# A change to a kernel

A Trainium2 kernel in raw Bass. Each change is traced through the code before it is run; then its result is given, and at the end why.

## The inputs

From the reference program:

~~~python
D_MODEL = 1024
BATCH = 1
SEQ = 256
DEPTH = 1
N_META = 16
CHUNK = 64
N_PAD = CHUNK - N_META
GLA_HEADS = 4
GLA_DK = 128
GLA_DV = 256
GLA_KEY = GLA_HEADS * GLA_DK
GLA_VAL = GLA_HEADS * GLA_DV
GATE_RANK = 16
GATE_TAU = 16.0
SSM_WIDTH = D_MODEL
SSM_GROUP = 16
SSM_GROUPS = SSM_WIDTH // SSM_GROUP
SSM_STATE = 64
D_FF = 4 * D_MODEL
EPS = 1e-6
Q_END = GLA_KEY
K_END = Q_END + GLA_KEY
V_END = K_END + GLA_VAL
R_END = V_END + GLA_VAL
A_END = R_END + GATE_RANK
U_END = A_END + SSM_WIDTH
G1_END = U_END + D_MODEL
IN_WIDTH = G1_END + D_MODEL
MEM_LEN = 256
M_HEADS = 4
M_DV = D_MODEL // 8
M_DQK = M_DV // 2
M_CONV = 4
M_CHUNK = 64
A_HEADS = 8
A_KV_HEADS = 2
A_DH = 64
WINDOW = 128
A_BLOCK = 128
X_HEADS = 4
X_DH = D_MODEL // X_HEADS
P_HEADS = 8
P_NKEYS = 128
P_EXPERTS = P_NKEYS * P_NKEYS
P_KEY_DIM = 128
P_TOPK = 16
P_TOKEN_BLOCK = 128
P_IN = sum(IN_SIZES)
MIX_WIDTH = M_HEADS * M_DV + A_HEADS * A_DH
_drawn_inputs = setup_inputs
def setup_inputs(seed=0):
    out = dict(first_inputs(seed))
    for name, value in second_inputs(seed + 1).items():
        if name != "x":
            out[name + "_2"] = value
    return out
def setup_inputs(seed=0):
    import zlib
    import numpy as np
    out = dict(_drawn_inputs(seed))
    spreads = {}
    factors = {'a_re': 8.0,
     'b_re': 3.515,
     'b_im': 3.522,
     'c_re': 3.534,
     'c_im': 3.562,
     'b_glu': 4.306,
     'g_mix_2': 7.583,
     'conv_b_2': 8.0,
     'b_igate_2': 200.0,
     'g_mhead_2': 8.0,
     'sinks_2': 8.0,
     'g_cross_2': 8.0,
     'g_mem_2': 8.0,
     'g_ffn_2': 8.0,
     'w_pq_2': 6.686,
     'sub_keys1_2': 6.816,
     'sub_keys2_2': 6.85,
     'expert_down_2': 7.399,
     'expert_up_2': 6.68,
     'g_final_2': 23.064}
    for name, (base, spread) in spreads.items():
        noise = np.random.default_rng([zlib.crc32(name.encode()), seed]).standard_normal(out[name].shape)
        drawn = base * np.exp(spread * noise) if base else spread * noise
        out[name] = __import__('jax').numpy.asarray(drawn.astype(out[name].dtype))
    for name, factor in factors.items():
        out[name] = (out[name] * factor).astype(out[name].dtype)
    return out
~~~

## The kernel

This version passes the check below. Parts that the changes do not touch are left out, as marked.

~~~python
from contextlib import ExitStack
import numpy as np
import concourse.bass as bass
from concourse import mybir
F32 = mybir.dt.float32
I32 = mybir.dt.int32
U32 = mybir.dt.uint32
ALU = mybir.AluOpType
ACT = mybir.ActivationFunctionType
AX = mybir.AxisListType
P = 128
D = 1024
KT = D // P
EPS = 1e-6
SEQ, META = 256, 16
T1 = META + SEQ
T2 = SEQ
CW = 256
RING = 4
FF = 4 * D
GH, GDK, GDV, GCH = 4, 128, 256, 64
GSTART = [0] + [META + GCH * i for i in range(SEQ // GCH)]
TOK1 = [(0, META), (META, P), (META + P, P)]
SG, SN, SHG = 64, 64, 16
# ... lines 25 to 31 stand in the diff
XH, XD = 4, 256
PH, PK, PTOP, PEXP = 8, 128, 16, 128 * 128
STEPS = [([0, 1, 2, 3], [1, 3]), ([4, 5, 6, 7], [5, 6, 7]), ([8, 9, 10, 11], [9, 11]), ([12, 13, 14, 15], [13, 15])]
STEPS0 = [(rows, []) for rows, _ in STEPS[:3]] + STEPS[3:]
STEPS1 = STEPS[:3] + [([12, 13], []), ([14, 15], [])]
SLOT = {i: k for k, i in enumerate(i for _, turned in STEPS for i in turned)}
NT = len(SLOT)
SOON = [4, 5, 6, 9, 10, 11, 12, 0, 3]
MQK_SCALE = MQK ** -0.5
MAGIC = 1.5 * 2.0 ** 23
NEG = -1.0e30
MAXNEG = -3.0e38
COLS = {}
_n = 0
for _name, _w in [("g_mix_pre", 8), ("g_mix_post", 8), ("g_ffn_pre", 8), ("g_ffn_post", 8), ("b_gate", 4),
                  ("gla_norm_g", 8), ("d_skip", 8), ("b_glu", 16), ("g_mix_2", 8), ("conv_w_2", 16),
                  ("conv_b_2", 4), ("g_mhead_2", 4), ("g_cross_2", 8), ("g_mem_2", 8), ("g_ffn_2", 8),
                  ("b_igate_2", 1), ("b_fgate_2", 1), ("sinks_2", 8)]:
    COLS[_name] = (_n, _w)
    _n += _w
NCOLS = _n
STREAM = [("u", 4), ("qk", 4), ("v", 4), ("r", 4), ("zg", 4), ("zs", 4), ("w_glu", 8), ("w_o_gla", 4),
          ("w_out", 4), ("xk0", 2), ("w_ff1", 16), ("w_ff2", 16), ("xk1", 2), ("mqk_mo", 4),
          ("aq", 2), ("mv", 2), ("xva", 3), ("w_out_2", 4), ("xvb", 1), ("xq", 4), ("xo", 4), ("pq", 7)]
FIRST = {}
_n = 0
for _name, _w in STREAM:
    FIRST[_name] = _n
    _n += _w
NCHUNK = _n
def layout(x):
# ... lines 63 to 65 left out
    q, k, v, r, al, u, zg, zs = (w1[:, b[i]:b[i + 1]] for i in range(8))
# ... lines 67 to 75 left out
    g = {"u": u, "qk": np.concatenate([q, k], 1), "r": r, "zg": zg, "zs": zs, "v": v, "w_glu": x["w_glu"][0],
# ... lines 77 to 94 left out
    cre, cim = (x[n][0].reshape(ST, 2, SHG, SN) for n in ("c_re", "c_im"))
    def cmat(m):
        o = np.zeros((2, SN, ST, 2, SHG), np.float32)
        for i in range(2):
            o[i, :, :, i, :] = m[:, i].transpose(2, 0, 1)
        return o.reshape(P, ST, 2 * SHG)
# ... lines 101 to 106 left out
    out = {
        "xT": fm(h), "w": np.concatenate([chunks(g[n]) for n, _ in STREAM]), "cols": table,
        "a_re": x["a_re"].reshape(ST, P), "a_im": x["a_im"].reshape(ST, P), "log_step": x["log_step"].reshape(ST, 2),
# ... lines 110 to 121 left out
def build(nc, a):
# ... lines 123 to 127 left out
    ring = sb("ring", [P, RING, KT, CW])
    feat = sb("feat", [P, 10, 8, T1])
    H, XN, SQ, UU, YS, QK, RR, ZG, ZS, EX = (feat[:, i] for i in range(10))
    FFH = feat[:, 3:7].rearrange("p s k t -> p (s k) t")[:, :, 0:T2]
    XNB, UUB, YSB, QKB, RRB, ZGB, ZSB, EXB = (s[:, :, META:T1] for s in (XN, UU, YS, QK, RR, ZG, ZS, EX))
    ZSF, YSF = ZS[:, :, 0:T2], YS[:, :, 0:T2]
    VT = sb("VT", [P, 3, D])
    arena = sb("arena", [P, ARENA])
    cols = sb("cols", [P, NCOLS])
    ident = sb("ident", [P, P])
    ones = sb("ones", [P, P])
    cmask = sb("cmask", [P, P])
    rmask = sb("rmask", [P, GH * T1])
    epsc = sb("epsc", [P, 1])
    keep = sb("keep", [P, 1])
    RT = sb("RT", [P, 2, T1])
    walow = sb("walow", [P, KT, 32])
    wgu = sb("wgu", [P, GH * GDK])
    alow = sb("alow", [P, T1])
    TIME = sb("TIME", [P, T1])
    at = [0]
    def carve(shape):
        n = int(np.prod(shape))
        v = arena[:, at[0]:at[0] + n]
        at[0] += n
        assert at[0] <= ARENA, at[0]
        if len(shape) == 2:
            v = v.rearrange("p (a b) -> p a b", a=shape[0])
        if len(shape) == 3:
            v = v.rearrange("p (a b c) -> p a b c", a=shape[0], b=shape[1])
        return v
    COS = carve([2 * STAB, T1])
    SIN = carve([2 * STAB, T1])
    BD = [carve([8, P]) for _ in range(2)]
# ... lines 162 to 168 stand in the diff
    TURN, PROD = SQ[:, 0:4], SQ[:, 4:8]
    at[0] = 0
    GA, GB, GC, GE, GF, GI, GK = (carve([GH, T1]) for _ in range(7))
    GS = carve([4, GH, GDV])
    KST = carve([3, GH, GDK])
    SCT = carve([3, GH, P])
    prm = RR[0:ST].rearrange("p k t -> p (k t)")
    psD = ctx.enter_context(nc.psum_tensor("psD", [P, 4, 512], F32))
    psB = ctx.enter_context(nc.psum_tensor("psB", [P, 2, 512], F32))
    psY = ctx.enter_context(nc.psum_tensor("psY", [P, 512], F32))
    psN = ctx.enter_context(nc.psum_tensor("psN", [P, 512], F32))
    s_w = [sem(f"s_w{j}") for j in range(RING)]
    s_chunk = sem("s_chunk")
    s_dev = sem("s_dev")
    s_x = [sem(f"s_x{i}") for i in range(2)]
    s_sq0 = sem("s_sq0")
    s_half, s_hev = sem("s_half"), sem("s_hev")
    s_cols = sem("s_cols")
    s_small = sem("s_small")
    s_s5 = sem("s_s5")
    s_s5b = sem("s_s5b")
    s_s5c = sem("s_s5c")
    s_zero = sem("s_zero")
    s_const = sem("s_const")
    s_v = sem("s_v")
    s_p = sem("s_p")
    s_a = sem("s_a")
# ... lines 196 to 199 left out
    s_bu, s_p12, s_rot, s_scan, s_r1, s_r2, s_y, s_ye, s_gs, s_tab, s_kp, s_turn = (
        sem(n) for n in ("s_bu", "s_p12", "s_rot", "s_scan", "s_r1", "s_r2", "s_y", "s_ye", "s_gs", "s_tab", "s_kp",
# ... lines 202 to 254 left out
    def norm0_act():
# ... lines 256 to 260 left out
        nc.scalar.activation(RT[:, 0, 0:T1], psN[:, 0:T1], ACT.Sqrt, bias=epsc[:, 0:1], scale=1.0 / D).then_inc(s_rt, 1)
    def norm0_pe():
        for k in range(KT):
            if k % 4 == 0:
                nc.tensor.wait_ge(s_sq0, k // 4 + 1)
            mm = nc.tensor.matmul(psN[:, 0:T1], ones[:, :], SQ[:, k], start=(k == 0), stop=(k == KT - 1))
        mm.then_inc(s_ms, 1)
    def norm0_dve(link):
        nc.vector.wait_ge(s_cols, 16)
        nc.vector.wait_ge(s_rt, 1)
        link(nc.vector.reciprocal(RT[:, 1, 0:T1], RT[:, 0, 0:T1]))
        for k in range(KT):
            nc.vector.wait_ge(s_x[k // 4], 16)
            nc.vector.scalar_tensor_tensor(out=XN[:, k], in0=H[:, k], scalar=col("g_mix_pre", k), in1=RT[:, 1, 0:T1],
# ... lines 275 to 281 left out
    def postnorm_dve(i, y, first, per, gain, link, mark):
# ... lines 283 to 286 left out
        for j in range(5):
            if j < 4:
                nc.vector.wait_ge(s_dev, first + per * (j + 1))
# ... lines 290 to 297 left out
    def add_dve(name):
        for j in range(4):
            c, v = FIRST[name] + j, slice(2 * j, 2 * j + 2)
            nc.vector.wait_ge(s_chunk, c + 1)
            (nc.vector.tensor_tensor(H2[:, v], H2[:, v], psD[:, 2 * (c % 2):2 * (c % 2) + 2, 0:T2], ALU.add)
             .then_inc(s_dev, 1))
    def dense_pe(first, n, x, T, hook=None):
        def body(it):
            for j in range(RING):
                slot, b = (first + j) % RING, 2 * ((first + j) % 2)
                nc.tensor.wait_ge(s_w[slot], ((first + j) // RING + it + 1) * 16)
                if first + j >= 2:
                    nc.tensor.wait_ge(s_dev, first + j - 1 + RING * it)
# ... lines 311 to 318 left out
    def one_act(first, j, T, out):
        nc.scalar.wait_ge(s_chunk, first + j + 1)
        out(0, j, psD[:, 2 * (j % 2):2 * (j % 2) + 2, 0:T]).then_inc(s_dev, 1)
    def dense_act(first, n, T, out):
        def body(it):
            for j in range(RING):
                b = 2 * ((first + j) % 2)
                nc.scalar.wait_ge(s_chunk, first + j + 1 + RING * it)
                out(it, j, psD[:, b:b + 2, 0:T]).then_inc(s_dev, 1)
# ... lines 328 to 334 left out
    BR, BI = (s[:, 0:4].rearrange("p k t -> p (k t)")[:, 0:8 * P].rearrange("p (q n) -> p q n", q=8) for s in (ZG, ZS))
    spare = ZG[0:ST, 4:8].rearrange("p k t -> p (k t)")
    EN, ER, EQ, QC, PHI, PHH, PHL, T2_ = (spare[:, i * P:(i + 1) * P] for i in range(8))
    def s5_param_dve(link):
# ... lines 339 to 357 left out
        dtb = DT.unsqueeze(2).to_broadcast([ST, 2, SN])
# ... lines 359 to 400 left out
        nc.vector.tensor_copy(LT[:, :, :].rearrange("p a j -> p (a j)"), psN[:, 0:4 * ST]).then_inc(s_ltc, 1)
        nc.vector.wait_ge(s_s5b, 32)
        for half in range(2):
# ... lines 404 to 411 left out
            for dst, (x1, x2), op in ((BD[0], (BR, BI), ALU.subtract), (BD[1], (BI, BR), ALU.add)):
# ... lines 413 to 415 left out
                if dst is BD[0]:
# ... lines 417 to 419 left out
    def s5_lam_pe():
        nc.tensor.wait_ge(s_lam, 1)
        nc.tensor.wait_ge(s_const, 1)
        for i, v in enumerate((MAG, PHI, PHH, PHL)):
            mm = nc.tensor.transpose(psN[:, i * ST:(i + 1) * ST], v, ident[0:ST, 0:ST])
        mm.then_inc(s_lt, 1)
    def s5_expand_pe(half):
# ... lines 427 to 430 left out
        for i in range(4):
            mm = nc.tensor.matmul(psB[:, i // 2, (i % 2) * 256:(i % 2) * 256 + 256],
                                  SEL[0:ST, 4 * half + i, :], FRI, start=True, stop=True)
# ... lines 434 to 448 left out
            ins = nc.vector.scalar_tensor_tensor(out=TURN[:, i], in0=TIME[:, :], scalar=LT[:, 3, j:j + 1], in1=TURN[:, i],
                                                 op0=ALU.mult, op1=ALU.subtract)
        link(ins)
        nc.vector.tensor_scalar(TURN, TURN, 0.5, -0.5, ALU.min, ALU.max).then_inc(s_turn, 1)
    def s5_table_act(g, link):
        nc.scalar.wait_ge(s_turn, g + 1)
        if g >= 2:
            nc.scalar.wait_ge(s_r1, (g - 1) * STAB)
            nc.scalar.wait_ge(s_r2, (g - 1) * STAB)
        link(nc.scalar.activation(PROD, TURN, ACT.Sin, scale=float(np.pi)))
        nc.scalar.activation(half(SIN, g), TURN, ACT.Sin, scale=float(2 * np.pi))
        link(nc.scalar.activation(PROD, PROD, ACT.Square))
        nc.scalar.activation(half(COS, g), PROD, ACT.Identity, scale=-2.0, bias=1.0).then_inc(s_tab, 1)
        nc.scalar.wait_ge(s_tab, g + 1)
    BUB = [psD[:, 2:4, 0:T1], psB[:, :, 0:T1]]
    def s5_bu(p):
        if p == 0:
            nc.tensor.wait_ge(s_bd, 2)
            nc.tensor.wait_ge(s_dev, FIRST["u"] + 2)
        else:
            nc.tensor.wait_ge(s_p12, 2 * p)
        if p % 4 == 0 and p >= 8:
            nc.tensor.wait_ge(s_dev, FIRST["u"] + p // 4 + 1)
        for c in range(2):
            for i in range(2):
                q, r = (2 * p + i) // 4, (2 * p + i) % 4
                mm = nc.tensor.matmul(BUB[i][:, c], BD[c][32 * r:32 * r + 32, q, :], UU[32 * r:32 * r + 32, q],
# ... lines 476 to 498 stand in the diff
        def rotate_in(j):
            nc.vector.wait_ge(s_bu, j + 1)
            nc.vector.wait_ge(s_tab, j // STAB + 1)
            if j >= 1:
                nc.vector.wait_ge(s_rot, j)
            nc.vector.tensor_tensor(P1, BUB[j % 2], bc(COS, j), ALU.mult)
            nc.vector.tensor_tensor(P2, BUB[j % 2], bc(SIN, j), ALU.mult).then_inc(s_p12, 1)
        def scan(j):
            nc.vector.wait_ge(s_rot, j + 1)
            if j >= 1:
                nc.vector.wait_ge(s_r1, j)
                nc.vector.wait_ge(s_r2, j)
            for c in range(2):
                m = LT[:, 0, j:j + 1].to_broadcast([P, T1])
# ... lines 513 to 521 stand in the diff
                                           op0=ALU.mult, op1=ALU.add).then_inc(s_ye, 1)
        for j in range(ST + 1):
            if j < ST:
                rotate_in(j)
            if j:
                scan(j - 1)
            if j == 1 or j in range(STAB, ST - STAB, STAB):
                s5_turns_dve(j // STAB + 1, link)
            if j >= 8 and j % 4 == 0:
                skip(j // 4 - 2)
        skip(ST // 4 - 1)
# ... lines 533 to 541 stand in the diff
            if j >= 2:
                nc.gpsimd.wait_ge(s_scan, j - 1)
            nc.gpsimd.tensor_tensor(WW[b][:, 0], P1[:, 0], P2[:, 1], ALU.add)
            nc.gpsimd.tensor_tensor(WW[b][:, 1], P1[:, 1], P2[:, 0], ALU.subtract).then_inc(s_rot, 1)
            if j:
                back(j - 1)
        back(ST - 1)
    LZ, LB = EX[:, 0:4], EX[:, 4:8]
    flat = lambda v: v.rearrange("p h t -> p (h t)")
    def gate_low_pe():
        nc.tensor.wait_ge(s_small, 32)
        for k in range(KT):
            r = 32 * (k % 4)
            mm = nc.tensor.matmul(psY[r:r + 32, 0:T1], walow[:, k, :], XN[:, k], start=(k < 4), stop=(k >= 4),
                                  tile_position=(0, r), skip_group_check=True)
        mm.then_inc(s_al, 1)
    def gate_up_pe(h):
        if h >= 2:
            nc.tensor.wait_ge(s_gzc, h - 1)
        (nc.tensor.matmul((psY, psN)[h % 2][:, 0:T1], wgu[:, h * P:(h + 1) * P], alow[:, :], start=True, stop=True)
         .then_inc(s_gz, 1))
    def gate_low_act():
        nc.scalar.wait_ge(s_al, 1)
        nc.scalar.activation(alow[:, :], psY[:, 0:T1], ACT.Identity).then_inc(s_alc, 1)
    def gate_up_act(h):
        nc.scalar.wait_ge(s_gz, h + 1)
        (nc.scalar.activation(LZ[:, h], (psY, psN)[h % 2][:, 0:T1], ACT.Identity, bias=col("b_gate", h))
         .then_inc(s_gzc, 1))
# ... lines 570 to 583 left out
    def gla_prep_dve(link):
        tt = nc.vector.tensor_tensor
        nc.vector.wait_ge(s_y, ST)
        nc.vector.wait_ge(s_r2, ST)
        body = lambda v: v[:, :, META:T1].rearrange("p h (c t) -> p h c t", t=GCH)
# ... lines 589 to 596 left out
        nc.vector.wait_ge(s_dev, FIRST["qk"] + 4)
# ... lines 598 to 604 left out
    def gla_exp_act(between):
        nc.scalar.wait_ge(s_gd, 1)
        nc.scalar.activation(GB, GB, ACT.Exp, scale=inv).then_inc(s_ge, 1)
        between()
        nc.scalar.activation(GC, GA, ACT.Exp, scale=inv)
        between()
        nc.scalar.activation(GE, LB, ACT.Exp, scale=inv)
        nc.scalar.activation(GA, GA, ACT.Exp, scale=-inv).then_inc(s_ge, 1)
    KTB = [psB[:, 0], psB[:, 1], psY]
    SCB = [psN, psB[:, 0], psB[:, 1]]
    def gla_keys_pe():
        nc.tensor.wait_ge(s_gq, 1)
        nc.tensor.wait_ge(s_ye, 8)
        for g, (t0, n) in enumerate(TOK1):
            for h in range(GH):
                if g:
                    mm = nc.tensor.transpose(KTB[g][:, h * P:(h + 1) * P], GK[:, h, t0:t0 + n], ident[:, :])
                for r in range(0, 0 if g else P, 32):
                    mm = nc.tensor.matmul(KTB[0][r:r + 32, h * P:(h + 1) * P], GK[:, h, 0:32], ident[:, :], start=True,
                                          stop=True, tile_position=(0, r), skip_group_check=True)
# ... lines 625 to 633 left out
    def gla_state_pe(c):
        g, r, n = ((0, 0, P), (1, 0, 64), (1, 64, 64), (2, 0, 64))[c]
        if c == 0:
            nc.tensor.wait_ge(s_dev, FIRST["v"] + 4)
# ... lines 638 to 641 left out
        for h in range(GH):
            mm = nc.tensor.matmul(psB[:, h // 2, (h % 2) * GDV:(h % 2) * GDV + GDV],
                                  KST[r:r + n, g, h, :], VT[r:r + n, g, h * GDV:(h + 1) * GDV],
                                  start=True, stop=True, tile_position=(r, 0))
# ... lines 646 to 669 left out
    def gla_out_pe(g):
        t0, n = TOK1[g]
        nc.tensor.wait_ge(s_st, 4)
        if g > 1:
            nc.tensor.wait_ge(s_oc, g - 1)
        for h in range(GH):
            for m in range(2):
                i = 2 * h + m
                o = psB[:, i // 4, (i % 4) * P:(i % 4) * P + n]
                vcol = h * GDV + m * P
                mm = nc.tensor.matmul(o, VT[0:n, g, vcol:vcol + P], SCT[0:n, g, h, 0:n], start=True,
                                      stop=False, skip_group_check=True)
                for half in range(2):
                    c = 2 * g - 1 + half
                    q = GC[:, h, GSTART[c]:GSTART[c] + GCH]
                    mm = nc.tensor.matmul(o[:, half * GCH:half * GCH + GCH], GS[:, c - 1, h, m * P:(m + 1) * P], q,
                                          start=False, stop=True, skip_group_check=True)
        mm.then_inc(s_o, 1)
# ... lines 688 to 694 left out
    def gla_root_act():
        for h in range(GH):
            nc.scalar.wait_ge(s_hms, h + 1)
            (nc.scalar.activation(GA[:, h, 0:T2], (psB[:, 0], psB[:, 1], psY, psN)[h][:, 0:T2], ACT.Sqrt,
                                  bias=epsc[:, 0:1], scale=1.0 / GDV).then_inc(s_hrt, 1))
    def gla_pe_norm():
        nc.tensor.wait_ge(s_osq, 2)
        for h in range(GH):
            for m in range(2):
                mm = nc.tensor.matmul((psB[:, 0], psB[:, 1], psY, psN)[h][:, 0:T2], ones[:, :], SQ[:, 2 * h + m, 0:T2],
                                      start=(m == 0), stop=(m == 1))
            mm.then_inc(s_hms, 1)
    def gla_dve_norm(link):
        nc.vector.wait_ge(s_osq, 2)
        nc.vector.wait_ge(s_gates, 1)
        for k in range(8):
            ins = nc.vector.scalar_tensor_tensor(out=QKB[:, k], in0=QKB[:, k], scalar=col("gla_norm_g", k),
                                                 in1=RRB[:, k], op0=ALU.mult, op1=ALU.mult)
        link(ins)
        for h in range(GH):
            nc.vector.wait_ge(s_hrt, h + 1)
            link(nc.vector.reciprocal(GB[:, h, 0:T2], GA[:, h, 0:T2]))
            v = QKB[:, 2 * h:2 * h + 2]
            (nc.vector.tensor_tensor(v, v, GB[:, h, 0:T2].unsqueeze(1).to_broadcast([P, 2, T2]), ALU.mult)
             .then_inc(s_og, 1))
    FILL = [(n, j) for n, jj in (("u", (2, 3)), ("qk", range(4)), ("v", range(4)), ("r", range(4)), ("zg", range(4)),
                                 ("zs", range(4))) for j in jj]
# ... lines 722 to 729 stand in the diff
            name, j = FILL[at_]
            c = FIRST[name] + j
            slot = c % RING
            if e == 0:
                nc.tensor.wait_ge(s_w[slot], (c // RING + 1) * 16)
                nc.tensor.wait_ge(s_dev, 1)
                if at_:
                    nc.tensor.wait_ge(s_hev, at_)
            if name == "v":
                g, k = (1, 2, 0)[e // KT], e % KT
                t0, w = TOK1[g]
                if e == 16:
                    nc.tensor.wait_ge(s_dev, c)
                if g:
                    mm = nc.tensor.matmul(psD[:, 0, (g == 2) * CW:(g == 2) * CW + CW], XN[:, k, t0:t0 + w],
                                          ring[:, slot, k, :], start=(k == 0), stop=(k == KT - 1), skip_group_check=True)
                else:
                    r = 32 * (k % 4)
                    mm = nc.tensor.matmul(psD[r:r + 32, 1, 0:CW], XN[:, k, 0:32], ring[:, slot, k, :], start=(k < 4),
                                          stop=(k >= 4), tile_position=(0, r), skip_group_check=True)
            else:
                m, k = e // KT, e % KT
                if e == KT:
                    nc.tensor.wait_ge(s_dev, c)
                x = XN if name in ("u", "qk") else XNB
                mm = nc.tensor.matmul(psD[:, m, 0:x.shape[2]], ring[:, slot, k, m * P:(m + 1) * P], x[:, k],
                                      start=(k == 0), stop=(k == KT - 1))
            if e == (15 if name == "v" else 7):
                mm.then_inc(s_half, 1)
            if e == CALLS[at_] - 1:
                mm.then_inc(s_chunk, 1)
        filled[0] += n
    def halves(calls):
        n, at_ = 0, 0
        for (name, _), w in zip(FILL, CALLS):
# ... lines 765 to 768 left out
    drained = [0]
    def drain(upto):
        for i in range(drained[0], upto):
            name, j = FILL[i // 2]
            c, m = FIRST[name] + j, i % 2
            if m == 0:
                nc.scalar.wait_ge(s_half, i // 2 + 1)
            else:
                nc.scalar.wait_ge(s_chunk, c + 1)
            if name == "v" and m == 0:
                dst, src = VT[:, 1:3, j * CW:(j + 1) * CW], psD[:, 0, :].rearrange("p (g n) -> p g n", g=2)
            elif name == "v":
                dst, src = VT[:, 0, j * CW:(j + 1) * CW], psD[:, 1, 0:CW]
            else:
                d = {"u": UU, "qk": QK, "r": RRB, "zg": ZGB, "zs": ZSB}[name]
                dst, src = d[:, 2 * j + m], psD[:, m, 0:d.shape[2]]
            scale = keep[:, 0:1] if name == "v" and m else 1.0
            nc.scalar.activation(dst, src, ACT.Identity, scale=scale).then_inc(s_dev if m else s_hev, 1)
        drained[0] = max(drained[0], upto)
    def chunk_pe(first, j, x, T, fresh=None, ready=None, clear=None, mid=None):
        c = first + j
        nc.tensor.wait_ge(s_w[c % RING], (c // RING + 1) * 16)
        if c >= 2:
            nc.tensor.wait_ge(s_dev, clear or c - 1)
        for m in range(2):
            for k in range(KT):
                if ready and m == 0:
                    ready(k)
                if fresh and m == 0:
                    nc.tensor.wait_ge(s_xn, KT * (fresh - 1) + k + 1)
                mm = nc.tensor.matmul(psD[:, 2 * (c % 2) + m, 0:T], ring[:, c % RING, k, m * P:(m + 1) * P],
                                      x[:, k], start=(k == 0), stop=(k == KT - 1))
            if m == 0 and mid:
                mid()
        mm.then_inc(s_chunk, 1)
    def evac(dst, func, base=0, T=T1):
        return lambda it, j, ps: nc.scalar.activation(dst[:, bass.ds(2 * j + 8 * it, 2), 0:T] if not isinstance(it, int)
# ... lines 806 to 820 stand in the diff
        nc.scalar.wait_ge(s_chunk, c + 1)
        for m in range(2):
            i = 2 * j + m
            dst = (UUB, EXB)[i // 8][:, i % 8]
            ins = nc.scalar.activation(dst, psD[:, 2 * (c % 2) + m, 0:T2], (ACT.Identity, ACT.Sigmoid)[i // 8],
                                       bias=col("b_glu", i))
        ins.then_inc(s_dev, 1)
    def ff2_pe(x, T):
        first = FIRST["w_ff2"]
        for mg in range(4):
            for kg in range(RING):
                c = first + 4 * mg + kg
                nc.tensor.wait_ge(s_w[c % RING], (c // RING + 1) * 16)
                if kg == 0:
                    nc.tensor.wait_ge(s_dev, first + (mg - 1 if mg < 2 else 4 * mg - 4))
                if mg == 0:
                    nc.tensor.wait_ge(s_ffh, 4 * kg + 4)
                for m in range(2):
                    for k in range(KT):
                        mm = nc.tensor.matmul(psD[:, 2 * (mg % 2) + m, 0:T], ring[:, c % RING, k, m * P:(m + 1) * P],
                                              x[:, KT * kg + k], start=(kg == 0 and k == 0),
                                              stop=(kg == RING - 1 and k == KT - 1), skip_group_check=True)
                mm.then_inc(s_chunk, 1)
    def ff2_act(dst, T):
        for mg in range(4):
            nc.scalar.wait_ge(s_chunk, FIRST["w_ff2"] + 4 * mg + 4)
            ps = psD[:, 2 * (mg % 2):2 * (mg % 2) + 2, 0:T]
            squares_act(mg, ps)
            nc.scalar.activation(dst[:, 2 * mg:2 * mg + 2, 0:T], ps, ACT.Identity).then_inc(s_dev, 4)
    H2 = H[:, :, META:T1]
# ... lines 851 to 858 left out
    CAT = ZS[:, :, 0:T2]
# ... lines 860 to 881 left out
    MX, NMX, SUM, ESK = (carve([2, AH]) for _ in range(4))
# ... lines 883 to 911 left out
    XMX, XNM, XSM, XRC = (carve([4, 2]) for _ in range(4))
    slot = lambda v: v.rearrange("p k t -> p (k t)")[:, 0:2 * D]
    soon = [carve([2 * D]) for _ in range(6)] + [VT[:, 0:2].rearrange("p a d -> p (a d)"), slot(ZS), slot(SQ)]
# ... lines 915 to 919 left out
    assert at[0] <= ARENA and FIRST["pq"] % RING == 0
# ... lines 921 to 928 left out
    def tok_pe(first, j, x, mid=None):
        c = first + j
        nc.tensor.wait_ge(s_w[c % RING], (c // RING + 1) * 16)
        nc.tensor.wait_ge(s_dev, c - 1)
        for g in range(2):
            for k in range(KT):
                mm = nc.tensor.matmul(psD[:, 2 * (c % 2) + g, 0:CW], x[:, k, g * P:(g + 1) * P], ring[:, c % RING, k, :],
# ... lines 936 to 939 left out
    def tok_act(first, j, dst):
        c = first + j
        nc.scalar.wait_ge(s_chunk, c + 1)
        (nc.scalar.activation(dst, psD[:, 2 * (c % 2):2 * (c % 2) + 2, 0:CW], ACT.Identity).then_inc(s_dev, 1))
    def pair_act(first, j, dst, func=ACT.Identity):
        c = first + j
        nc.scalar.wait_ge(s_chunk, c + 1)
        (nc.scalar.activation(dst, psD[:, 2 * (c % 2):2 * (c % 2) + 2, 0:T2], func).then_inc(s_dev, 1))
    def small2_pe():
        nc.tensor.wait_ge(s_kv, 32)
        for k in range(KT):
            r = 32 * (k % 4)
            mm = nc.tensor.matmul(psY[r:r + 32, 0:T2], wif[:, k, :], XN2[:, k], start=(k < 4), stop=(k >= 4),
                                  tile_position=(0, r), skip_group_check=True)
# ... lines 954 to 1034 left out
    def mscore_pe():
        nc.tensor.wait_ge(s_silu, 1)
        nc.tensor.wait_ge(s_de, MH)
        for h in range(MH):
            r = 64 * (h % 2)
            q, k = MQK[r:r + 64, h // 2], MQK[r:r + 64, 2 + h // 2]
            nc.tensor.matmul(RB[h][:, 0:T2], k[:, 0:P], q, start=True, stop=True, tile_position=(r, 0))
            (nc.tensor.matmul(RB[h][:, T2:T2 + P], k[:, P:T2], q[:, P:T2], start=True, stop=True, tile_position=(r, 0))
# ... lines 1043 to 1049 left out
    def mnum_pe():
        nc.tensor.wait_ge(s_dev, FIRST["mv"] + 2)
# ... lines 1052 to 1103 left out
    def vfill_pe(n):
        for i in range(vfilled[0], vfilled[0] + n):
# ... lines 1106 to 1108 left out
            if k == 0:
                nc.tensor.wait_ge(s_w[c % RING], (c // RING + 1) * 16)
                if h < 2 or h % 2:
                    nc.tensor.wait_ge(s_dev, FIRST["mv"] + h // 2)
# ... lines 1113 to 1115 left out
            mm = nc.tensor.matmul(vbank(h), x[:, k, g * P:(g + 1) * P], ring[:, c % RING, k, :], start=(k == 0),
# ... lines 1117 to 1120 left out
    def vdrain_act(h):
# ... lines 1122 to 1128 left out
        nc.scalar.activation(dst, vbank(h), ACT.Identity).then_inc(s_dev if g else s_vev, 1)
    WS = [psD[:, i] for i in range(2)]
    def wscore_pe(heads):
        nc.tensor.wait_ge(s_dev, FIRST["aq"] + 2)
        nc.tensor.wait_ge(s_aks, 2)
        for i in heads:
# ... lines 1135 to 1138 left out
            nc.tensor.matmul(o[:, 0:P], q[:, 0:P], k[:, 0:P], start=True, stop=True, tile_position=(r, 0))
            (nc.tensor.matmul(o[:, P:3 * P], q[:, P:T2], k[:, 0:T2], start=True, stop=True, tile_position=(r, 0))
# ... lines 1141 to 1181 left out
    def wproduct_pe(i):
# ... lines 1183 to 1191 left out
        nc.tensor.matmul(o[:, 0:T2], AV[:, 0, kv], p[:, 0:T2], start=True, stop=False, tile_position=(0, r),
                         skip_group_check=True)
        mm = nc.tensor.matmul(o[:, P:T2], AV[:, 1, kv], p[:, T2:3 * P], start=False, stop=True,
                              tile_position=(0, r), skip_group_check=True)
# ... lines 1196 to 1272 left out
    def cross_scores_pe(h):
        nc.tensor.wait_ge(s_dev, FIRST["xq"] + h + 1)
# ... lines 1275 to 1280 left out
    def cross_turn_pe(t, p):
        n = 2 * p + t
        nc.tensor.wait_ge(s_xpn, n + 1)
        nc.tensor.wait_ge(s_dev, FIRST["xq"] + 4)
# ... lines 1285 to 1298 left out
    def residual_pe(t):
# ... lines 1300 to 1302 left out
        else:
            nc.tensor.wait_ge(s_dev, FIRST["xq"] + 3)
# ... lines 1305 to 1307 left out
    def project_pe(t, js, ks):
        for j in js:
            c = FIRST["xo"] + j
            for k in ks:
                if t == 0 and k == 0:
                    nc.tensor.wait_ge(s_w[c % RING], (c // RING + 1) * 16)
                if j == js[0] and k % 4 == 0:
                    nc.tensor.wait_ge(s_xoc, 2 * t + k // 4 + 1)
                mm = nc.tensor.matmul(XSUM[t, j // 2][:, (j % 2) * CW:(j % 2) * CW + CW], OX[:, k, blk(t)],
                                      ring[:, c % RING, k, :], start=False, stop=True, skip_group_check=True)
# ... lines 1318 to 1529 left out
    def filled_pair(g, i):
        if g == 0:
            return i // len(SOON) + 1
        return g + sum(pair(0, j) == i for j in range(PTOP))
    def used(g, i):
        return (s_usev, NUP[g, i]) if (g, i) in NUP else (s_uset, NTURN[g, i])
    def peer_pe():
        sums = ((psY, psN), (psB[:, 0], psB[:, 1]))
        def scores(h):
            nc.tensor.wait_ge(s_psc, max(h + 2, 4))
            nc.tensor.wait_ge(s_dev, FIRST["xq"] + 4 + h)
# ... lines 1541 to 1550 left out
        def weigh(t, g, fixed=1, first=False):
            for _, turned in steps(fixed):
                for i in turned:
                    nc.tensor.wait_ge(s_diag, NTURN[fixed, i] if g is None else NTURN[1, i] + NT * (g - 1))
# ... lines 1555 to 1717 left out
    def up_dve(g, q):
# ... lines 1719 to 1721 left out
        for n, i in enumerate(own):
# ... lines 1723 to 1729 left out
            if (t, acc is ACB) not in begun:
                begun.add((t, acc is ACB))
# ... lines 1732 to 1741 left out
    def peer_dve(link):
# ... lines 1743 to 1746 left out
        def close(t):
            dve.wait_ge(s_uset, max(n for (g, _), n in NTURN.items() if g // PH == t))
# ... lines 1749 to 1800 left out
    def _(sp):
# ... lines 1802 to 1809 left out
        for j in range(RING):
            load(j, j)
        with sp.Fori(1, NCHUNK // RING, 1) as it:
            for j in range(RING):
                sp.wait_ge(s_chunk, RING * it + (j + 1 - RING))
                load(j, RING * it + j)
        for c in range(NCHUNK // RING * RING, NCHUNK):
            sp.wait_ge(s_chunk, c + 1 - RING)
            load(c % RING, c)
        finish(sp)
    @block.gpsimd
    def _(pool):
# ... lines 1822 to 1839 left out
        g.affine_select(out=ident[:, :], in_=ident[:, :], compare_op=ALU.not_equal, fill=1.0, base=0,
                        pattern=[[-1, P]], channel_multiplier=1)
        v = SEL[0:ST].rearrange("p q (r c) -> p q r c", r=4)
        g.affine_select(out=v, in_=v, compare_op=ALU.not_equal, fill=1.0, base=0,
                        pattern=[[-4, 8], [-1, 4], [0, 32]], channel_multiplier=1)
        link(g.affine_select(out=cmask[:, :], in_=ones[:, :], compare_op=ALU.is_ge, fill=0.0, base=0,
                             pattern=[[1, P]], channel_multiplier=-1))
        g.memset(cmask[0:GCH, GCH:P], 0.0).then_inc(s_const, 1)
        g.iota(TIME[:, :].bitcast(I32), pattern=[[1, T1]], base=-(T1 // 2), channel_multiplier=0).then_inc(s_time, 1)
# ... lines 1849 to 1855 left out
        pool.wait_ge(s_y, ST)
# ... lines 1857 to 1865 left out
        g.affine_select(out=NEGC, in_=NEGC, compare_op=ALU.is_ge, fill=NEG, base=0, pattern=[[1, P]],
                        channel_multiplier=-1)
        for b in (0, 2):
            g.affine_select(out=MASK3[:, b], in_=MASK3[:, b], compare_op=ALU.is_ge, fill=NEG, base=0,
                            pattern=[[-1, P]], channel_multiplier=1)
        g.affine_select(out=MASK3[:, 1], in_=MASK3[:, 1], compare_op=ALU.is_ge, fill=NEG, base=-1,
# ... lines 1872 to 1875 left out
        g.affine_select(out=SELH[0:MH], in_=SELH[0:MH], compare_op=ALU.not_equal, fill=1.0, base=0,
# ... lines 1877 to 1887 left out
    def _(act):
        act.dma_start(AR[0:ST], a["a_re"]).then_inc(s_s5, 16)
        act.dma_start(AI[0:ST], a["a_im"]).then_inc(s_s5, 16)
        act.dma_start(LST[0:ST], a["log_step"]).then_inc(s_s5, 16)
# ... lines 1892 to 1902 left out
        act.wait_ge(s_const, 1)
        norm0_act()
        act.wait_ge(s_cols, 16)
        for j in range(2):
            one_act(FIRST["u"], j, T1, evac(UU, ACT.Identity))
        act.wait_ge(s_time, 2)
        act.wait_ge(s_ltc, 1)
        s5_turns_act(0)
        gate_low_act()
        s5_table_act(0, link)
        drain(2)
        gate_up_act(0)
        gate_up_act(1)
        s5_turns_act(1)
        gate_up_act(2)
        gate_up_act(3)
        for p in range(ST // 2):
            drain(halves(EARLY + PAIR * p + 9))
            g = p // 2 + 1
            if p % 2 == 0 and g < ST // STAB:
                s5_table_act(g, link)
            if p % 2 == 1 and g + 1 < ST // STAB + 1 and g + 1 <= ST // STAB - 1:
                s5_turns_act(g + 1)
            if p == ST // 2 - 2:
                gate_act(link)
            drain(halves(EARLY + PAIR * (p + 1)))
        drain(halves(EARLY + PAIR * (ST // 2) + LATE))
# ... lines 1930 to 1949 stand in the diff
            c, v = FIRST["w_out"] + j, slice(2 * j, 2 * j + 2)
            ps = psD[:, 2 * (c % 2):2 * (c % 2) + 2, 0:T2]
            act.wait_ge(s_chunk, c + 1)
            if j == 0:
                act.activation(YSF[:, v], ps, ACT.Identity).then_inc(s_dev, 1)
                root_act(1)
                act.wait_ge(s_dev, c + 1)
                squares_act(j, YSF[:, v])
            else:
                squares_act(j, ps)
                act.activation(YSF[:, v], ps, ACT.Identity).then_inc(s_dev, 1)
        root_act(2)
        def residual_squares(n):
            for j in range(4):
                act.wait_ge(s_hp, 4 * n + j + 1)
                squares_act(j, H2[:, 2 * j:2 * j + 2])
        residual_squares(0)
        pair_act(FIRST["xk0"], 0, KX[:, 0:2])
        root_act(3)
        pair_act(FIRST["xk0"], 1, KX[:, 2:4])
        dense_act(FIRST["w_ff1"], 4, T2, evac(FFH, ACT.Relu, T=T2))
        ff2_act(ZSF, T2)
        root_act(4)
        residual_squares(1)
        pair_act(FIRST["xk1"], 0, KX[:, 4:6])
        root_act(5)
        pair_act(FIRST["xk1"], 1, KX[:, 6:8])
# ... lines 1977 to 1987 left out
        def sum_squares(name):
            for j in range(4):
                act.wait_ge(s_dev, FIRST[name] + j + 1)
# ... lines 1991 to 1997 left out
    def _(dve):
# ... lines 1999 to 2014 left out
        dve.wait_ge(s_dev, FIRST["w_glu"] + 8)
# ... lines 2016 to 2018 left out
        for j in range(RING):
            v = slice(2 * j, 2 * j + 2)
            dve.wait_ge(s_dev, FIRST["w_o_gla"] + j + 1)
# ... lines 2022 to 2028 left out
        def square(it):
            for j in range(RING):
                dve.wait_ge(s_dev, FIRST["w_ff1"] + 4 * it + (j + 1))
# ... lines 2032 to 2036 left out
        squares_dve(5, link)
        prenorm_dve(5, H2, "g_mix_2", XN2, link)
        link(dve.memset(MQKP[:, :, 0:3], 0.0))
        dve.wait_ge(s_dev, FIRST["mqk_mo"] + 2)
        conv_dve(link)
        attention_dve(link)
        add_dve("w_out_2")
        squares_dve(6, link)
        prenorm_dve(6, H2, "g_cross_2", XN2, link)
        blocks_dve(link)
        peer_dve(link)
    @block.tensor
    def _(pe):
        pe.wait_ge(s_const, 1)
        norm0_pe()
        chunk_pe(FIRST["u"], 0, XN, T1, fresh=1)
        chunk_pe(FIRST["u"], 1, XN, T1)
        s5_lam_pe()
        s5_expand_pe(0)
        gate_low_pe()
        fill(8)
        s5_expand_pe(1)
        fill(8)
        pe.wait_ge(s_ltc, 1)
        pe.wait_ge(s_alc, 1)
        gate_up_pe(0)
        gate_up_pe(1)
        gate_up_pe(2)
# ... lines 2065 to 2077 stand in the diff
        gla_scores_pe()
        fill(10)
# ... lines 2080 to 2093 stand in the diff
        chunk_pe(FIRST["w_out"], 0, RRB, T2, ready=lambda k: pe.wait_ge(s_mix, k // 2 + 1))
        memory_sums_pe()
        for j in range(1, RING):
            chunk_pe(FIRST["w_out"], j, RRB, T2)
        sums_pe(2)
        chunk_pe(FIRST["xk0"], 0, MEM, T2, fresh=2)
        chunk_pe(FIRST["xk0"], 1, MEM, T2, mid=lambda: sums_pe(3))
        for j in range(4):
            chunk_pe(FIRST["w_ff1"], j, XN2, T2, fresh=None if j else 3)
        dense_pe(FIRST["w_ff1"] + RING, 3, XN2, T2)
        ff2_pe(FFH, T2)
        sums_pe(4)
        chunk_pe(FIRST["xk1"], 0, MEM, T2, clear=FIRST["w_ff2"] + 12)
        chunk_pe(FIRST["xk1"], 1, MEM, T2, mid=lambda: sums_pe(5))
        for j in range(4):
            chunk_pe(FIRST["mqk_mo"], j, XN2, T2, fresh=4 if j == 0 else None)
        small2_pe()
        for j in range(2):
            chunk_pe(FIRST["aq"], j, XN2, T2)
        attention_pe()
        def mixed(k):
            if k < 4:
                pe.wait_ge(s_cat, k + 1)
            else:
                pe.wait_ge(s_woc, k - 3)
        for j in range(4):
            chunk_pe(FIRST["w_out_2"], j, CAT, T2, ready=None if j else mixed, clear=None if j else FIRST["w_out_2"])
# ... lines 2121 to 2137 left out
~~~

## The check

Each version is built for the chip and then run in the instruction-level simulator with its race detector on. The run must end, and the outputs must be finite and agree with the reference within bounds. A version can fail by a data race, a semaphore race, a deadlock, NaN or inf, wrong values, a read of memory that it has not written, or a refusal by the build. The simulator fills memory that was never written with NaN and refuses most reads of bytes that still belong to an earlier tile.

## Change 1, to the kernel above

~~~diff
--- before.py
+++ after.py
@@ -25,7 +25,7 @@
 ST = SG * SN // P
 STAB = 4
 ARENA = 16688
-EARLY, PAIR, LATE = 16, 17, 12
+EARLY, PAIR, LATE, SIX = 16, 21, 6, 6
 KEYS = EARLY + 16 * PAIR + 44
 MH, MQK, MV = 4, 64, 128
 AH, AKV, ADH = 8, 2, 64
@@ -162,7 +162,8 @@
     CM = [carve([ST, 2 * SHG]) for _ in range(3)]
     P1, P2, ZZ = (carve([2, T1]) for _ in range(3))
     WW = [carve([2, T1]) for _ in range(2)]
-    R1, R2 = ([carve([2, T1]) for _ in range(4)] for _ in range(2))
+    R1, R2 = ([carve([2, T1]) for _ in range(4)] + [ZS[:, 4 + 2 * i:6 + 2 * i]] for i in range(2))
+    NR = len(R1)
     s5_end = at[0]
     SEL = VT[:, 0].rearrange("p (q c) -> p q c", q=8)
     LT = carve([4, ST])
@@ -476,23 +477,22 @@
                                       start=True, stop=True, tile_position=(32 * r, 0))
         mm.then_inc(s_bu, 2)
     YB = [psY, psN]
-    def s5_y(p):
-        q, r = p // 2, 2 * (p % 2)
-        if p == 0:
+    def s5_y(q):
+        if q == 0:
             nc.tensor.wait_ge(s_cn, 1)
             nc.tensor.wait_ge(s_gzc, GH)
-        if r == 0 and q >= 2:
+        if q >= 2:
             nc.tensor.wait_ge(s_ye, q - 1)
-        nc.tensor.wait_ge(s_r1, 2 * p + 2)
-        nc.tensor.wait_ge(s_r2, 2 * p + 2)
+        nc.tensor.wait_ge(s_r1, 4 * q + 4)
+        nc.tensor.wait_ge(s_r2, 4 * q + 4)
         for term in range(4):
-            for i in range(2):
-                j = 2 * p + i
-                b = j % 4
+            for i in range(4):
+                j = 4 * q + i
+                b = j % NR
                 c, x = ((CM[0], R1[b][:, 0]), (CM[1], R2[b][:, 1]), (CM[2], R2[b][:, 0]), (CM[2], R1[b][:, 1]))[term]
-                mm = nc.tensor.matmul(YB[q % 2][32 * (r + i):32 * (r + i) + 32, 0:T1], c[:, j, :], x,
-                                      start=(term == 0), stop=(term == 3), tile_position=(0, 32 * (r + i)))
-        mm.then_inc(s_y, 2)
+                mm = nc.tensor.matmul(YB[q % 2][32 * i:32 * i + 32, 0:T1], c[:, j, :], x, start=(term == 0),
+                                      stop=(term == 3), tile_position=(0, 32 * i))
+        mm.then_inc(s_y, 4)
     def bc(tab, j):
         return tab[:, j % (2 * STAB)].unsqueeze(1).to_broadcast([P, 2, T1])
     def s5_dve(link):
@@ -513,9 +513,9 @@
                 ins = nc.vector.tensor_tensor_scan(ZZ[:, c], m, WW[j % 2][:, c], 0.0, ALU.mult, ALU.add)
             ins.then_inc(s_scan, 1)
             nc.vector.wait_ge(s_scan, j + 1)
-            if j >= 4:
-                nc.vector.wait_ge(s_y, j - 3)
-            nc.vector.tensor_tensor(R1[j % 4], ZZ, bc(COS, j), ALU.mult).then_inc(s_r1, 1)
+            if j >= NR:
+                nc.vector.wait_ge(s_y, 4 * ((j - NR) // 4 + 1))
+            nc.vector.tensor_tensor(R1[j % NR], ZZ, bc(COS, j), ALU.mult).then_inc(s_r1, 1)
         def skip(q):
             nc.vector.wait_ge(s_y, 4 * q + 4)
             nc.vector.scalar_tensor_tensor(out=YS[:, q], in0=UU[:, q], scalar=col("d_skip", q), in1=YB[q % 2][:, 0:T1],
@@ -533,9 +533,9 @@
     def s5_pool():
         def back(j):
             nc.gpsimd.wait_ge(s_scan, j + 1)
-            if j >= 4:
-                nc.gpsimd.wait_ge(s_y, j - 3)
-            nc.gpsimd.tensor_tensor(R2[j % 4], ZZ, bc(SIN, j), ALU.mult).then_inc(s_r2, 1)
+            if j >= NR:
+                nc.gpsimd.wait_ge(s_y, 4 * ((j - NR) // 4 + 1))
+            nc.gpsimd.tensor_tensor(R2[j % NR], ZZ, bc(SIN, j), ALU.mult).then_inc(s_r2, 1)
         for j in range(ST):
             b = j % 2
             nc.gpsimd.wait_ge(s_p12, j + 1)
@@ -722,8 +722,14 @@
     CALLS = [24 if n == "v" else 16 for n, _ in FILL]
     filled = [0]
     def fill(n):
-        for i in range(filled[0], min(filled[0] + n, sum(CALLS))):
+        for i in range(filled[0], filled[0] + n):
             at_, e = 0, i
+            if i >= sum(CALLS):
+                if i == sum(CALLS):
+                    nc.tensor.wait_ge(s_dev, FIRST["zs"] + 4)
+                    nc.tensor.wait_ge(s_gs, 1)
+                glu_half((i - sum(CALLS)) // KT, (i - sum(CALLS)) % KT)
+                continue
             while e >= CALLS[at_]:
                 e -= CALLS[at_]
                 at_ += 1
@@ -806,15 +812,15 @@
                                                       else dst[:, 2 * j + 8 * it:2 * j + 8 * it + 2, 0:T], ps, func)
     s_gated = sem("s_gated")
     s_mix, s_ffh = sem("s_mix"), sem("s_ffh")
-    def glu_half(i):
+    def glu_half(i, only=None):
         c, m = FIRST["w_glu"] + i // 2, i % 2
-        if m == 0:
+        if m == 0 and not only:
             nc.tensor.wait_ge(s_w[c % RING], (c // RING + 1) * 16)
             nc.tensor.wait_ge(s_dev, c - 1)
-        for k in range(KT):
+        for k in range(KT) if only is None else (only,):
             mm = nc.tensor.matmul(psD[:, 2 * (c % 2) + m, 0:T2], ring[:, c % RING, k, m * P:(m + 1) * P], YSB[:, k],
                                   start=(k == 0), stop=(k == KT - 1))
-        if m:
+        if m and k == KT - 1:
             mm.then_inc(s_chunk, 1)
     def glu_act(j):
         c = FIRST["w_glu"] + j
@@ -1930,20 +1936,23 @@
         act.wait_ge(s_ye, 8)
         act.activation(YSB, YSB, ACT.Gelu_apprx_tanh).then_inc(s_gs, 1)
         drain(halves(KEYS - 16))
-        gla_exp_act(lambda: drain(drained[0] + 1))
+        gla_exp_act(lambda: drain(min(drained[0] + 1, 2 * len(FILL))))
         drain(2 * len(FILL))
         act.wait_ge(s_dev, FIRST["zs"] + 4)
+        glu_act(0)
         link(act.activation(RRB, RRB, ACT.Silu))
+        glu_act(1)
         link(act.activation(ZGB, ZGB, ACT.Sigmoid))
         act.activation(ZSB, ZSB, ACT.Sigmoid).then_inc(s_gates, 1)
-        glu_act(0)
+        glu_act(2)
+        glu_act(3)
         gla_out_act(1)
-        glu_act(1)
+        glu_act(4)
         gla_out_act(2)
-        glu_act(2)
+        glu_act(5)
         gla_root_act()
-        for j in range(3, 2 * RING):
-            glu_act(j)
+        glu_act(6)
+        glu_act(7)
         dense_act(FIRST["w_o_gla"], 1, T2, evac(RRB, ACT.Identity, T=T2))
         memory_squares_act()
         for j in range(RING):
@@ -2065,13 +2074,12 @@
         gate_up_pe(3)
         for p in range(ST // 2):
             s5_bu(p)
-            fill(2)
-            if p >= 2:
-                s5_y(p - 2)
-            fill(PAIR - 2)
-        s5_y(ST // 2 - 2)
-        fill(LATE // 2)
-        s5_y(ST // 2 - 1)
+            fill(SIX)
+            if p >= 3 and p % 2:
+                s5_y((p - 3) // 2)
+            fill(PAIR - SIX)
+        fill(LATE)
+        s5_y(ST // 4 - 1)
         fill(KEYS - filled[0])
         gla_keys_pe()
         fill(8)
@@ -2080,14 +2088,12 @@
         for c in range(4):
             gla_state_pe(c)
             fill(6)
-        fill(sum(CALLS) - filled[0])
-        pe.wait_ge(s_dev, FIRST["zs"] + 4)
-        pe.wait_ge(s_gs, 1)
-        for i in range(16):
+        fill(sum(CALLS) + 8 * KT - filled[0])
+        for i in range(8, 16):
             glu_half(i)
-            if i in (1, 3):
-                gla_out_pe(i // 2 + 1)
-            if i == 6:
+            if i in (8, 9):
+                gla_out_pe(i - 7)
+            if i == 11:
                 gla_pe_norm()
         pe.wait_ge(s_og, GH)
         dense_pe(FIRST["w_o_gla"], 1, QKB, T2)
~~~

### Trace

1. Hunks in order.
 - Constants: PAIR 17→21, LATE 12→6, new SIX=6; KEYS becomes 16+336+44=396.
 - R1/R2 gain a fifth buffer in ZS[:,4:6] and ZS[:,6:8]; NR=5.
 - `s5_y` takes four tiles per call, adds 4 to s_y, and indexes j % NR.
 - DVE `scan` and Pool `back` get a new s_y threshold.
 - `fill` runs past sum(CALLS) into `glu_half`, after waits on s_dev and s_gs.
 - `glu_half` gets `only`, one k per call.
 - ACT tail: `glu_act` calls move earlier; the drain lambda gets a min.
 - PE S5 loop: y on odd p only. PE GLA tail: halves 0..7 come through `fill`, 8..15 directly.

2. Counts. FILL has 2+20=22 entries, and CALLS sums to 18*16+4*24=384. Starts: u 0, qk 32, v 96, r 192, zg 256, zs 320. `fill(8)` twice gives 16=EARLY, the loop ends at 352, LATE gives 358, and `fill(KEYS - filled[0])` reaches 396. So 12 GLU calls run before `gla_keys_pe`. Then come 404, 414, four times 6 to 438, and the last fill of 10 to 448 = 384+64. Halves 0..7 are complete, and `range(8, 16)` continues exactly.

3. Fifth buffer shape and precedence. The generator yields `list + [ZS slice]` for i=0,1; each slice is [P,2,T1], like the carves. The carve order and the arena total do not change. SBUF is legal for both DVE and Pool.

4. Do the ring waits protect the buffers? Step j reuses the buffer of j-5, read by group (j-5)//4, complete at s_y = 4*((j-5)//4+1). j=5 waits 4 (group 0); j=8 waits 4 (tile 3); j=9 waits 8 (tile 4); j=31 waits 28 (tile 26, group 6). The formula matches, and R2 uses the same one.

5. Is there a cycle between y and scan? `s5_y(q)` needs s_r1 ≥ 4q+4, so scan(4q+3), which waits s_y ≥ 4q, met by y(q-1). On PE, y(q) sits at p=2q+3 behind `s5_bu(2q+3)`, which waits s_p12 ≥ 4q+6, so rotate_in(4q+5). DVE runs that after scan(4q+3) but before scan(4q+4). It needs s_rot 4q+5, and Pool does rot(4q+4) before back(4q+3). So bu passes without y(q). Next, bu(2q+4) needs rotate_in(4q+7), behind scan(4q+6), which waits 4q+4: y(q) is already issued. bu(2q+5) needs rotate_in(4q+9), behind scan(4q+8), again 4q+4. First trip: p=3 issues y(0). Last: p=15 issues y(6), then LATE, then y(7). s_y ends at 32, which the `s_y, ST` waiters expect.

6. YB reuse: y(q≥2) waits s_ye ≥ q-1, so skip(q-2) at j=4q. For q=2, skip(0) at j=8 waits s_y 4, from p=3; bu(7) already needs rotate_in(13), beyond that. skip(7) needs s_y 32. Four output tiles now share a bank in four distinct quadrants; the Trainium skill's PSUM page makes `first_mm` clear per bank × quadrant, so the four starts do not clear each other.

7. ACT against PE in the loop. On even p, ACT drains up to 25+21p calls, then the table for g=p/2+1, waiting s_r1 ≥ 2p and s_turn. scan(2p-1) needs y(p/2-2), issued at p-1. On odd p the drain target lies 9 calls into the fills, past y((p-3)/2), whose scan(2p-3) uses a table made earlier. Turns at j=2p+2 wait on ACT at odd p; of the y calls, DVE before that needs none newer than y((p-3)/2). No loop appears.

8. Does a zs drain overwrite R1[4] or R2[4]? ZS[:,4:8] belongs to zs chunks 2 and 3, starting at call 352. ACT's loop ends at halves(352), the first 40 halves, writing only ZS[:,0:4] from zs. LATE's six calls leave half 41 unfinished (it ends at 360). So s_half for it comes from a matmul issued after s5_y(7); the TensorE page states that matmuls complete in program order. ACT also waits `s_ye, 8` first. The WAR on ZS closes twice over.

9. Does anyone hold ZS[:,4:8] before j=4? BI uses only ZS[:,0:4], `spare` lies in ZG, prm in RR. The full parameter code is left out; the printed views show no user of those slots. Every reader follows the writes of the same j, so nothing unwritten is read.

10. PE wait at i=384: `s_dev ≥ 24` and `s_gs ≥ 1`. ACT after halves(358) waits s_ye 8 (from y(7), already issued), runs the Gelu and increments s_gs. It then drains halves(380), which is 43 halves since zs3's first half ends at 376. The 44th is drained by the first `between`, after s_gd. s_gd comes from DVE's `gla_prep_dve`, whose printed waits (s_y 32, s_r2 32, s_dev 8) are all met without PE going past 384. Half 44 ends at call 383, before the wait. The second `between` is capped at 44. No deadlock.

11. `glu_half` with `only`: `not only` is true for 0 and None, false for 1..7, so the waits run once per chunk. start at k=0, stop and increment at k=7. Chunk 24 uses psD banks 0,1, emptied at s_dev 24. Chunk 25 uses banks 2,3, the old BUB[0], whose DVE reads precede s_ye 8 and hence s_gs. Between partial halves, the keys, scores and states use psB and psY, so no bank is shared.

12. Handshake. glu_act(0) needs s_chunk 25 (call 399, in the fill after keys). Half 4 (call 416) waits s_dev 25. glu_act(1) needs call 415, after state 0; half 6 (call 432) waits 26. glu_act(2) needs 431, glu_act(3) needs 447. Half 8 (c=28) waits 27. Then out(1), half 9, out(2) behind gla_out_act(1); glu_act(4) needs half 9. Half 10 waits 28. glu_act(5) needs half 11, before `gla_pe_norm`; half 12 waits 29 and half 14 waits 30, both available. The printed ACT body holds nothing that keys, scores or states need after the exps.

13. Could s_gates, now behind glu_act(1), starve DVE? Its printed waiter is `gla_dve_norm`, behind s_osq 2, later still. No cycle.

14. Earlier glu_act writes. Calls 0..3 write UUB, last read by skip and s5_bu, finished before s_ye 8. glu_act(4),(5) write EXB[:,0:4], i.e. LZ, before gla_out_act(2). They follow gla_out_act(1), whose product on PE follows s_st 4; LZ's gate work is consumed before the exps. Ordered.

15. Forecast: every count and wait traced closes. The riskiest new access is R1[4]/R2[4] inside ZS, closed by the 352 boundary, LATE's six calls, which leave half 41 unfinished, and `act.wait_ge(s_ye, 8)`. The remaining doubt is in left-out users of ZS[:,4:8] and EX. The version is expected to pass.

Verdict before the run: it passes the check (chance of passing: 82 in 100).

### Result

The version passed the check.

## Why change 1 passed

A near version failed with a data race:

~~~text
RaceCondition: Single-core race (core 0)
WRITE(feat) without proper synchronization with prior op READ(feat) which is PE instruction #606, but this WRITE is only synchronized with PE instructions through #600.
Prior Instruction I-6089 :  PE Matmult out=[dt.float32@psN_set+16384:[[512, 32], [1, 272]]] in=[dt.float32@feat_set+18496:[[21760, 128], [1, 272]], dt.float32@arena_set+7328:[[16688, 128], [1, 32]]] start_tensor_calc=True stop_tensor_calc=False tile_size=(128, 32) tile_position=(0, 32) 
[cut]
~~~

From that version to this one:

~~~diff
--- before.py
+++ after.py
@@ -26,5 +26,5 @@
 STAB = 4
 ARENA = 16688
-EARLY, PAIR, LATE, SIX = 16, 21, 12, 6
+EARLY, PAIR, LATE, SIX = 16, 21, 6, 6
 KEYS = EARLY + 16 * PAIR + 44
 MH, MQK, MV = 4, 64, 128
~~~

The tightest place is the fifth buffer. `R1[4]` is `ZS[:, 4:6]` and `R2[4]` is `ZS[:, 6:8]`, the rows that zs chunks 2 and 3 fill through ACT's `drain`. By the code's counts, `fill` stands at 16 + 16*21 = 352 after the S5 loop. The first half of zs chunk 2 needs calls 352 to 359.

With `LATE` 6 the fill stops at 358, so `drain(halves(EARLY + PAIR * (ST // 2) + LATE))` covers 40 halves. The 41st half is finished by PE after `s5_y(7)` and drained after `act.wait_ge(s_ye, 8)`.

With 12 it stops at 364. The half's `s_half` increment precedes `s5_y(7)`, and ACT drains `ZSB[:, 4]` before that wait. The message fits: feat offset 18496 = 8*2176 + 4*272 is `ZS[:, 4]`. psN, tile position (0, 32) and start without stop give term 0, i = 1, j = 29 (29 % 5 = 4) of `s5_y(7)`. The writer is cut, but is likely this drain: from call 359, calls 360 to 363 and the i = 0 matmul put that read six matmuls later, as 606 is to 600.

The deciding rule, from the code and the message: a write over bytes that another engine reads must be ordered after the last read, as by a wait for a semaphore raised by that read or by a later compute instruction of the reading engine. The TensorE page's in-order completion makes the later `s_half` sufficient.

On a chip. No chip run of this version is shown, and a pass in the simulator leaves that open.

The trace in hindsight. The forecast was right. Step 8 decided it: "LATE's six calls leave half 41 unfinished (it ends at 360)", exactly the line in which the near version differs.

Step 5 is false in "behind scan(4q+6)" and "behind scan(4q+8)": `rotate_in(j)` follows `scan(j - 2)`, so they are scan(4q+5) and scan(4q+7). Both still wait for 4q+4. Step 14 is false in "glu_act(4),(5) write EXB[:,0:4], i.e. LZ, before gla_out_act(2)": only `glu_act(4)` precedes it, writing `EXB[:, 0:2]`; `glu_act(5)` follows.

Steps 9, 10 and 14 rested partly on left-out lines: other users of ZS, the increment of s_gd, the readers of LZ. The pass settles those doubts for the simulator.

To carry over. When a scratch buffer is placed in rows that a later, interleaved stage fills, count the calls issued before the buffer's last reader. Check that the semaphore releasing the first overwrite is raised after that reader, since a tuning constant such as `LATE` can decide it.
